# A change to a kernel

A Trainium2 kernel in Tile. Each change is traced through the code before it is run; then its result is given, and at the end why.

## The inputs

From the reference program:

~~~python
D_MODEL = 1024
BATCH = 1
SEQ = 512
DEPTH = 2
N_MIXERS = 2
N_SSD_LAYERS = (DEPTH + 1) // 2
N_HGRN_LAYERS = DEPTH // 2
SSD_EXPAND = 2
SSD_D_INNER = SSD_EXPAND * D_MODEL
SSD_HEAD_DIM = 64
SSD_N_HEADS = SSD_D_INNER // SSD_HEAD_DIM
SSD_N_GROUPS = 4
SSD_HEADS_PER_GROUP = SSD_N_HEADS // SSD_N_GROUPS
SSD_D_STATE = 128
SSD_CONV_WIDTH = 4
SSD_CHUNK = 128
SSD_BC_DIM = SSD_N_GROUPS * SSD_D_STATE
SSD_CONV_DIM = SSD_D_INNER + 2 * SSD_BC_DIM
SSD_IN_DIM = SSD_D_INNER + SSD_CONV_DIM + SSD_N_HEADS
HGRN_EXPAND = 128
HGRN_N_HEADS = D_MODEL // HGRN_EXPAND
HGRN_HEAD_V = D_MODEL // HGRN_N_HEADS
HGRN_CHUNK = 64
HGRN_IN_DIM = 4 * D_MODEL
D_FF = 4 * D_MODEL
PLE_DIM = 256
DEEPNORM_ALPHA = (2.0 * DEPTH) ** 0.25
DEEPNORM_BETA = (8.0 * DEPTH) ** -0.25
LN_EPS = 1e-5
RMS_EPS = 1e-5
kernel_name = "hybrid_ssd_hgrn2_deepnorm_trunk"
~~~

The reference program's inputs, by name, type and shape:

~~~text
x: float32 [1, 512, 1024]
p: float32 [2, 1, 512, 256]
ssd_w_in: float32 [1, 1024, 5152]
ssd_conv_w: float32 [1, 4, 3072]
ssd_conv_b: float32 [1, 3072]
ssd_dt_bias: float32 [1, 32]
ssd_a_log: float32 [1, 32]
ssd_d: float32 [1, 32]
ssd_norm_w: float32 [1, 2048]
ssd_w_out: float32 [1, 2048, 1024]
hgrn_w_in: float32 [1, 1024, 4096]
hgrn_lower_bounds: float32 [1, 1024]
hgrn_norm_w: float32 [1, 128]
hgrn_w_out: float32 [1, 1024, 1024]
ln_g: float32 [2, 2, 1024]
ln_b: float32 [2, 2, 1024]
mlp_w1: float32 [2, 1024, 4096]
mlp_w2: float32 [2, 4096, 1024]
ple_w_proj: float32 [2, 256, 1024]
ple_w_gate: float32 [2, 1024, 1024]
~~~

## The kernel

This version passes the check below. Parts that the changes do not touch are left out, as marked.

~~~python
from contextlib import ExitStack
import numpy as np
import concourse.bass as bass
from concourse import mybir
from concourse._compat import with_exitstack
F32 = mybir.dt.float32
F32R = mybir.dt.float32r
U8 = mybir.dt.uint8
AF = mybir.ActivationFunctionType
ALU = mybir.AluOpType
PSUM = bass.MemoryType.PSUM
P = 128
T = 512
NCH = 4
D = 1024
DI = 2048
NG = 4
FF = 4096
PLE = 256
ALPHA = 4.0 ** 0.25
EPS = 1e-5
LEAD = 100
RAWS = 3
FIRST = 1000
SOON = 40
TURN = 200
PERIODS = ("TTTTTTTT",) + 3 * ("TTQTQTQTQTQTQTQ",) + ("QQQQQQQ",)
SUMS = (150, 300, 300, 300)
JOBS = "q0 q1 v0 q2 q3 g0 q4 q5 v1 q6 q7 g1 o".split()
LEADIN = 6.0
GAPS = (6.0, 12.0, 9.0, 9.0), (11.0, 10.0, 10.0, 10.0), (12.0, 11.0, 11.0, 11.0), (10.0, 9.0, 5.0, 4.0), (4.0, 4.0, 5.0, 0.0)
CONSTS = dict(ident=P, triu=P, eps=1, convw=96, convb=24, dskip=16, snw=16, dtc=2, hlb=8, hnw=1)
@with_exitstack
def trunk(ctx: ExitStack, tc, a):
    nc = tc.nc
    pool = lambda name, bufs, **kw: ctx.enter_context(tc.tile_pool(name=name, bufs=bufs, **kw))
    cpool = pool("consts", 1)
    raws = pool("raws", RAWS)
    whip = pool("whip", 6)
    wlop = pool("wlop", 6)
    b8 = pool("b8", 9)
    accp = pool("accp", 1)
    w4 = pool("w4", 2)
    sm = pool("sm", 2)
    pad = pool("pad", 1)
    psj = pool("psj", 4, space=PSUM)
    pst = pool("pst", 1, space=PSUM)
    psy = pool("psy", 1, space=PSUM)
    psm = pool("psm", 1, space=PSUM)
    uid = [0]
    def nm(s):
        uid[0] += 1
        return f"{s}_{uid[0]}"
    def mk(p, shape, tag, dt=F32, **kw):
        return p.tile(list(shape), dt, tag=tag, name=nm(tag), **kw)
    def f32(t):
        return t.bitcast(F32)
    two = dict(cv=2, cm=2, cbm=2, pv=2)
    mlp = dict(r=8, blk=2, sg=2)
    bufs = dict(ssd=dict(two, xs=3, sz=3, btok=2, xdt=2, xw=2, ecs=2, ss=2), mlp0=mlp, hgrn=dict(qx=2, f=2, k=4, qo=2, qt=4, xc=2, gg=2, tot=4, sc=2, scd=2, btok=2), mlp1=mlp)
    phase = []
    def begin(name):
        if phase:
            phase[1].__exit__(None, None, None)
            phase.clear()
        phase.append(tc.tile_pool(name=name, bufs=1, reuse_waits="tile"))
        phase.append(phase[0].__enter__())
        phase.reverse()
        phase.append(bufs[name])
    def tmp(tag, shape, dt=F32):
        return mk(phase[0], shape, tag, dt, bufs=phase[2].get(tag, 1))
    def bank(p, tag):
        return mk(p, [P, T], tag)
    def bc(ap, axis, n):
        v = ap.unsqueeze(axis)
        shape = list(v.shape)
        shape[axis] = n
        return v.to_broadcast(shape)
    def unit(src, lead=LEAD):
        n = src.shape[1]
        with tc.high_priority(offset=lead):
            raw = mk(raws, [P, 1024], "raw")
            nc.sync.dma_start(raw[:, :n], src)
        return split(raw[:, :n], lead)
    def split(f, lead=LEAD):
        n = f.shape[1]
        with tc.high_priority(offset=lead):
            hi = mk(whip, [P, 1024], "whi", F32R)
            nc.scalar.copy(hi[:, :n], f)
            lo = mk(wlop, [P, 1024], "wlo", F32R)
            nc.vector.tensor_sub(lo[:, :n], f, f32(hi[:, :n]))
        return hi, lo
    def mm3(out, sh, sl, mh, ml, start, stop, **kw):
        nc.tensor.matmul(out, sh, mh, start=start, stop=False, **kw)
        nc.tensor.matmul(out, sh, ml, start=False, stop=False, **kw)
        nc.tensor.matmul(out, sl, mh, start=False, stop=stop, **kw)
    class Split:
        def __init__(self, n):
            self.hi = [mk(b8, [P, 4, T], "b8", F32R) for _ in range((n + 3) // 4)]
            self.lo = [mk(b8, [P, 4, T], "b8", F32R) for _ in range((n + 3) // 4)]
        def h(self, k, sl=slice(0, T)):
            return self.hi[k // 4][:, k % 4, sl]
        def l(self, k, sl=slice(0, T)):
            return self.lo[k // 4][:, k % 4, sl]
    def project(src, xs, ps, m=P, tok=slice(0, T)):
        hi, lo = src
        for k in range(8):
            c = slice(k * m, (k + 1) * m)
            mm3(ps[:m, tok], hi[:, c], lo[:, c], xs.h(k, tok), xs.l(k, tok), k == 0, k == 7)
    nc.gpsimd.memset(mk(pad, [P, 16], "pad"), 0.0)
    begin("ssd")
    acc = mk(accp, [P, NCH, D], "acc")
    zero = tmp("y", [P, P])
    with tc.high_priority(offset=FIRST + 100):
        nc.vector.memset(zero, 0.0)
        rest = bank(psm, "pm")
# ... lines 117 to 119 left out
    early = [(mk(whip, [P, 4, 256], "whi", F32R), mk(wlop, [P, 4, 256], "wlo", F32R)) for _ in range(2)]
    with tc.high_priority(offset=FIRST):
        slots = [acc[:, k, 0:768] for k in range(4)]
        slots += [mk(w4, [P, 2, T], "ab"[k % 2]).rearrange("p a t -> p (a t)")[:, 0:768] for k in range(4)]
        for k in range(8):
            nc.sync.dma_start(slots[k], a["xw"][k])
            if k == 3:
                dtw = mk(raws, [P, 1024], "raw")
                nc.sync.dma_start(dtw[:, :256], a["wdt"])
        for k in range(8):
            hi, lo = (v[:, k % 4, :] for v in early[k // 4])
            x, w = slots[k][:, 0:T], slots[k][:, T:768]
            nc.scalar.copy(x_s.h(k), x)
            if k == 0:
                nc.vector.tensor_copy(hi, w)
            else:
                nc.scalar.copy(hi, w)
            nc.vector.tensor_sub(lo, w, f32(hi))
            nc.vector.tensor_sub(x_s.l(k), x, f32(x_s.h(k)))
    cst = mk(cpool, [P, sum(CONSTS.values())], "cst")
    nc.sync.dma_start(cst, a["cst"])
    cols, at = {}, 0
    for name, n in CONSTS.items():
# ... lines 143 to 152 left out
    def ln_params(i):
        g = mk(w4, [P, D], "a")
        b = mk(w4, [P, D], "b")
        nc.sync.dma_start(g, a["ln"][2 * i : 2 * i + 1, :].to_broadcast([P, D]))
        nc.sync.dma_start(b, a["ln"][2 * i + 1 : 2 * i + 2, :].to_broadcast([P, D]))
        return g, b
    def layer_norm(c, gb, sums, junk):
# ... lines 160 to 182 left out
    def transpose_split(src, dst, c):
# ... lines 184 to 189 left out
        for q, pt in enumerate(pts):
            v = pt.rearrange("p (j t) -> p j t", j=4)
            h = dst.hi[q][:, :, sl]
            with tc.high_priority(offset=TURN):
                nc.scalar.copy(h, v)
                nc.vector.tensor_sub(dst.lo[q][:, :, sl], v, f32(h))
    def out_part(units, n, xs, c, h, first, scale, last=False, sums=None):
        sl = slice(c * P, (c + 1) * P)
        ps = bank(psj, "pj")
        for k in range(n):
            hi, lo = units[k // 2]
            ks = slice((k % 2) * 512, (k % 2 + 1) * 512)
            mm3(ps, xs.h(k, sl), xs.l(k, sl), hi[:, ks], lo[:, ks], k == 0, k == n - 1)
        d = acc[:, c, h * 512 : (h + 1) * 512]
        with tc.high_priority(offset=SOON if last else 0):
            if scale is not None:
                nc.vector.scalar_tensor_tensor(d, ps, scale[:, c : c + 1], d, ALU.mult, ALU.add)
            elif sums is not None:
                nc.vector.tensor_tensor_reduce(d, ps, d, 1.0, 0.0, ALU.add, ALU.add, sums[:, c, h : h + 1])
            elif first:
                nc.vector.scalar_tensor_tensor(d, d, ALPHA, ps, ALU.mult, ALU.add)
            else:
                nc.vector.tensor_add(d, ps, d)
    def out_project(w, xs, first, after=None, turned=None, sums=None, scale=None):
        if after is not None:
            units = [unit(w[i]) for i in range(4)]
            for c in range(NCH):
                for h in range(2):
                    out_part(units[2 * h : 2 * h + 2], 4, xs, c, h, first, scale, True, sums)
                after(c)
                turned(c)
        else:
            for h in range(2):
                units = [unit(w[2 * h + i]) for i in range(2)]
                for c in range(NCH):
                    out_part(units, 4, xs, c, h, first, scale)
    def norm(i, junk=lambda: tmp("sg", [P, T])):
        gb = ln_params(i)
        h_s = Split(8)
        sums = mk(sm, [P, NCH, 2], "lnsum") if i else None
        def chunk(c):
            with tc.high_priority(offset=SOON if c < 2 or i % 2 == 0 else 0):
                layer_norm(c, gb, sums, junk)
        return h_s, chunk, lambda c: transpose_split(acc[:, c, :], h_s, c), sums
    def half_blocks(blk, z0, z1, p):
        ks = slice(2 * p, 2 * p + 2)
        a11, a12, a21, a22 = z0[:, :, 256:], z1[:, :, 256:], z0[:, :, :256], z1[:, :, :256]
        def put(name, f):
            hi, lo = blk[name][:, 0, ks, :], blk[name][:, 1, ks, :]
            nc.scalar.copy(hi, f)
            nc.vector.tensor_sub(lo, f, f32(hi))
        put("a11", a11)
        put("a22", a22)
        nc.vector.tensor_add(a22, a21, a22)
        put("a12", a12)
        nc.vector.tensor_sub(a21, a11, a21)
        nc.vector.tensor_sub(a11, a22, a11)
        nc.vector.tensor_sub(a12, a12, a11)
        put("s2", a11)
        put("s3", a21)
        put("s1", a22)
        put("s4", a12)
    def weight_sums(w, lead):
        t = [[None, None] for _ in range(4)]
        def load(i, u, src):
            t[i][u] = tmp("r", [P, 1024])
            nc.sync.dma_start(t[i][u], src)
        with tc.high_priority(offset=lead):
            for u in range(2):
                load(0, u, w[0][1][u])
                load(2, u, w[1][1][u])
                nc.vector.tensor_sub(t[2][u], t[2][u], t[0][u])
                load(1, u, w[0][0][u])
                nc.vector.tensor_sub(t[0][u], t[0][u], t[1][u])
                nc.vector.tensor_add(t[1][u], t[2][u], t[1][u])
            for u in range(2):
                load(3, u, w[1][0][u])
                nc.vector.tensor_sub(t[3][u], t[3][u], t[1][u])
        return t
    def block_product(w, blk, lead, first, after=None, turns=None, sums=None):
        t1, t2, t3, t4 = weight_sums(w, lead)
        seen = set() if first else {(i, j) for i in range(2) for j in range(2)}
        banks = {}
        def product(x, f, name, start, i, j, turns=None):
            us = [split(v) if f in (t1, t2, t3, t4) else unit(v) for v in f]
            if start:
                banks[name] = [bank(psy, "py%d" % c) if name == "x" else bank(psj, "pj") for c in range(2)]
            t = blk[x]
            for c in range(2):
                ps = banks[name][c]
                sl = slice(c * P, (c + 1) * P)
                for k in range(4):
                    hi, lo = us[k // 2]
                    ks = slice((k % 2) * 512, (k % 2 + 1) * 512)
                    w_ = hi[:, ks], lo[:, ks]
                    mm3(ps, t[:, 0, k, sl], t[:, 1, k, sl], *w_, start and k == 0, k == 3, skip_group_check=True)
                    if turns and (c, k) == (0, 3):
                        turns()
                d = acc[:, 2 - 2 * i + c, j * 512 : (j + 1) * 512]
                with tc.high_priority(offset=SOON if after else 0):
                    if after and f in (w[1][0], t1, t4, w[1][1]):
                        nc.vector.tensor_tensor_reduce(
                            d, ps, d, 1.0, 0.0, ALU.add, ALU.add, sums[:, 2 - 2 * i + c, j : j + 1]
                        )
                    elif (i, j) in seen:
                        nc.vector.tensor_add(d, ps, d)
                    else:
                        nc.vector.scalar_tensor_tensor(d, d, ALPHA, ps, ALU.mult, ALU.add)
            seen.add((i, j))
        p1 = lambda: product("a11", w[0][0], "x", True, 0, 0)
        p2 = lambda: product("a12", w[1][0], "z", True, 0, 0)
        p6 = lambda: product("s2", t2, "x", False, 1, 0)
        p7 = lambda: product("s3", t3, "y", True, 1, 1)
        p5 = lambda: product("s1", t1, "x", False, 1, 1)
        p4 = lambda: product("a22", t4, "y", False, 1, 0)
        p3 = lambda: product("s4", w[1][1], "x", False, 0, 1, turns)
        for f in (p1, p7, p6, p4, p5, p2, p3) if after else (p1, p2, p6, p7, p5, p4, p3):
            f()
            if after and f is p5:
                after(0), after(1)
            if after and f is p3:
                after(2), after(3)
            yield
    def mlp_and_gate(layer, h_s, last):
        w1, w2 = a[f"w1_{layer}"], a[f"w2_{layer}"]
        blocks = {}
        def hidden(g):
            names = ("a11", "a12", "a22", "s1", "s2", "s3", "s4")
            blocks[g] = {
                n: tmp("blk", [P, 2, 4, 256], F32R) if n in ("s3", "s4") else mk(b8, [P, 2, 4, 256], "b8", F32R)
                for n in names
            }
            for p in range(2):
                tiles = [4 * (2 * g + r) + 2 * p + i for r in range(2) for i in range(2)]
                us = []
                if g == p == 0:
                    for m in tiles:
                        us.append((unit(w1[m]), bank(psj, "pj")))
                        project(us[-1][0], h_s, us[-1][1], tok=slice(0, 256))
                zs = []
                for r in range(2):
                    z = mk(w4, [P, 2, T], "ab"[r])
                    for i in range(2):
                        if us:
                            u, ps = us[2 * r + i]
                            project(u, h_s, ps, tok=slice(256, 512))
                        else:
                            ps = bank(psj, "pj")
                            project(unit(w1[tiles[2 * r + i]]), h_s, ps)
                        nc.scalar.activation(z[:, i], ps, AF.Relu)
                        if i == 1:
                            nc.scalar.activation(z, z, AF.Square)
                            zs.append(z)
                            if r == 1:
                                half_blocks(blocks[g], *zs, p)
                        yield
        for g, period in enumerate(PERIODS):
            if g < 4:
                tiles = hidden(g)
            if g > 0:
                if g == 4:
                    h_s, after, turned, sums = norm(2 * layer + 1)
                    p_s = (mk(w4, [P, 2, T], "a", F32R), mk(w4, [P, 2, T], "b", F32R))
                    praw = mk(raws, [P, 1024], "raw")
                    nc.sync.dma_start(praw, a[f"pT_{layer}"].rearrange("p k t -> p (k t)"))
                    praw = praw.rearrange("p (k t) -> p k t", k=2)
                    nc.scalar.copy(p_s[0], praw)
                    nc.vector.tensor_sub(p_s[1], praw, f32(p_s[0]))
                w = [[[w2[8 * g - 8 + 4 * i + 2 * j + u] for u in range(2)] for j in range(2)] for i in range(2)]
                products = block_product(w, blocks.pop(g - 1), SUMS[g - 1], g == 1, *((after, lambda: turned(0), sums) if g == 4 else ()))
            for op in period:
                next(tiles if op == "T" else products)
        x_n = None if last else Split(8)
        late = []
        def turn(h, c):
            sl = slice(c * P, (c + 1) * P)
            pt = bank(pst, "pt")
            for j in range(4):
                nc.tensor.transpose(pt[:, j * P : (j + 1) * P], acc[:, c, h * 512 + j * P : h * 512 + (j + 1) * P], ident)
            v = pt.rearrange("p (j t) -> p j t", j=4)
            hh = x_n.hi[h][:, :, sl]
            nc.scalar.copy(hh, v)
            nc.vector.tensor_sub(x_n.lo[h][:, :, sl], v, f32(hh))
        pps = {}
        def proj(c, pu):
            pp = pps[c] = bank(*((psj, "pj") if c > 1 and pps else (psy, "py%d" % (c % 2))))
            for k in range(2):
                ks = slice(k * 512, (k + 1) * 512)
                mm3(pp, p_s[0][:, k, c * P : (c + 1) * P], p_s[1][:, k, c * P : (c + 1) * P], pu[0][:, ks], pu[1][:, ks], k == 0, k == 1)
        for h in range(2):
            pu = unit(a[f"wp_{layer}"][h])
            gu = [unit(a[f"wg_{layer}"][4 * h + j]) for j in range(4)]
            for c in range(NCH):
                sl = slice(c * P, (c + 1) * P)
                if h == c == 0:
                    for i in range(NCH):
                        proj(i, pu)
                        if i == 1:
                            turned(1)
                if h == 1:
                    proj(c, pu)
                pp = pps.pop(c)
                pg = bank(psj, "pj")
                sg = tmp("sg", [P, T])
                parts = 2 if last and h == 1 and c == NCH - 1 else 1
                for i in range(parts):
                    n = 512 // parts
                    if i:
                        pg = bank(psj, "pj")
                    cs = slice(i * n, (i + 1) * n)
                    for k in range(8):
                        ks = slice((k % 2) * 512 + i * n, (k % 2) * 512 + (i + 1) * n)
                        mh, ml = gu[k // 2][0][:, ks], gu[k // 2][1][:, ks]
                        mm3(pg[:, cs], h_s.h(k, sl), h_s.l(k, sl), mh, ml, k == 0, k == 7)
                        if h == 0 and c < 2 and k == 2:
                            turned(c + 2)
                    nc.scalar.activation(sg[:, cs], pg[:, cs], AF.Sigmoid)
                    nc.vector.tensor_mul(sg[:, cs], pp[:, cs], sg[:, cs])
                    fs = slice(h * 512 + i * n, h * 512 + (i + 1) * n)
                    d = acc[:, c, fs]
                    nc.vector.tensor_add(d, sg[:, cs], d)
                    if last:
                        nc.sync.dma_start(a["out"][c * P : (c + 1) * P, fs], d)
                while late:
                    late.pop(0)()
                if not last:
                    late.append(lambda h=h, c=c: turn(h, c))
        return x_n, late
    ps = bank(psj, "pj")
    first = [bank(psy, "py0"), bank(psy, "py1")]
    for k in range(8):
        if k == 6:
            for i in range(8):
                for c in range(NCH):
                    nc.tensor.matmul(
                        ps[32 * c : 32 * c + 32, 0:P],
                        dtw[:, 32 * i : 32 * i + 32],
                        slots[i][:, c * P : (c + 1) * P],
                        start=i == 0,
                        stop=i == 7,
                        skip_group_check=True,
                    )
        parts = [tuple(v[:, k % 4, i * P : (i + 1) * P] for v in early[k // 4]) for i in range(2)]
        if k == 0:
            for out, (hi, lo) in zip(first, parts):
                nc.tensor.matmul(out, hi, x_s.h(0), start=True, stop=False)
            for out, (hi, lo) in zip(first, parts):
                nc.tensor.matmul(out, lo, x_s.h(0), start=False, stop=False)
            for out, (hi, lo) in zip(first, parts):
                nc.tensor.matmul(out, hi, x_s.l(0), start=False, stop=False)
        else:
            for out, (hi, lo) in zip(first, parts):
                mm3(out, hi, lo, x_s.h(k), x_s.l(k), False, k == 7)
    row = lambda tag: tmp(tag, [P, P])
    dtb, alog = dtc[:, 0:1], dtc[:, 1:2]
    pre = ps[:, 0:P]
    ab = row("xs")
    nc.scalar.activation(ab, pre, AF.Abs, bias=dtb)
    nc.scalar.activation(ab, ab, AF.Exp, scale=-1.0)
    vb = row("sz")
    nc.vector.tensor_scalar(vb, pre, dtb, 0.0, ALU.add, ALU.max)
    up = row("cv")
    nc.vector.tensor_scalar_add(up, ab, 1.0)
    r1 = row("cbm")
    nc.vector.scalar_tensor_tensor(r1, up, -1.0, ab, ALU.add, ALU.subtract)
    ru = row("cbm")
    nc.vector.reciprocal(ru, up)
    nc.vector.tensor_mul(r1, r1, ru)
    nc.scalar.activation(up, up, AF.Ln)
    nc.vector.tensor_sub(up, up, r1)
    dt = row("xdt")
    nc.vector.tensor_add(dt, vb, up)
    ea = mk(cpool, [P, 1], "ea")
    nc.scalar.activation(ea, alog, AF.Exp)
    da = row("xs")
    nc.vector.tensor_scalar(da, dt, ea, -1.0, ALU.mult, ALU.mult)
    cs = row("y")
    nc.vector.tensor_tensor_scan(cs, ones_l, da, 0.0, ALU.mult, ALU.add)
    csd = a["csd"]
    for c in range(NCH):
        nc.sync.dma_start(csd[:, c * P : (c + 1) * P], cs[32 * c : 32 * c + 32, :])
    wt = row("sz")
    nc.scalar.activation(wt, cs, AF.Exp, scale=-1.0, bias=cs[:, P - 1 : P])
    nc.vector.tensor_mul(wt, wt, dt)
    def dt_tail():
        pt = bank(psm, "pm")
        for i, src in enumerate((dt, wt, cs)):
            nc.tensor.transpose(pt[:, i * P : (i + 1) * P], src, ident)
        t = mk(cpool, [P, 3, NCH, 32], "toks")
        nc.vector.tensor_copy(t, pt[:, : 3 * P].rearrange("p (i c h) -> p i c h", i=3, c=NCH))
        return [t[:, i] for i in range(3)]
    def conv_silu(ps, i, out):
        cv = tmp("cv", [P, T])
        nc.scalar.activation(cv, ps, AF.Identity, scale=convw[:, i, 3:4], bias=convb[:, i : i + 1])
        for k in range(3):
            d = 3 - k
            nc.vector.scalar_tensor_tensor(cv[:, d:], ps[:, : T - d], convw[:, i, k : k + 1], cv[:, d:], ALU.mult, ALU.add)
        nc.scalar.activation(out, cv, AF.Silu)
    wssd = a["wssd"]
    def projected(i):
        if i < 2:
            return first[i]
        ps = bank(psj, "pj")
        project(unit(wssd[i - 2]), x_s, ps)
        return ps
    def bc_group(g):
        bcm = []
        for which in range(2):
            ps = projected(10 * g + which)
            t = tmp(("bm", "cm")[which], [P, T])
            conv_silu(ps, 16 + 4 * which + g, t)
            bcm.append(t)
        return bcm
    def bc_prep(bcm, pt, spare):
        bm, cm = bcm
        for c in range(3):
            nc.tensor.transpose(pt[:, c * P : (c + 1) * P], bm[:, c * P : (c + 1) * P], ident)
        btok = tmp("btok", [P, 3, P])
        nc.scalar.copy(btok, pt[:, : 3 * P].rearrange("p (c n) -> p c n", c=3))
        pc = bank(psy, spare)
        for c in range(NCH):
            sl = slice(c * P, (c + 1) * P)
            nc.tensor.matmul(pc[:, sl], bm[:, sl], cm[:, sl], start=True, stop=True)
        cbm = tmp("cbm", [P, T])
        nc.vector.tensor_mul(
            cbm.rearrange("p (c l) -> p c l", c=NCH), pc.rearrange("p (c l) -> p c l", c=NCH), bc(triu, 1, NCH)
        )
        return btok, cbm, cm
    toks = []
    prep, live, decay = {}, {}, {}
    def x_part(j):
        ps = projected(10 * (j // 4) + 2 + 2 * (j % 4))
        xs = tmp("xs", [P, T])
        conv_silu(ps, j, xs)
        live[j] = [xs]
    def z_part(j):
        ps = projected(10 * (j // 4) + 3 + 2 * (j % 4))
        sz = tmp("sz", [P, T])
        nc.scalar.activation(sz, ps, AF.Silu)
        live[j].append(sz)
    def load_decay(j):
        csb = mk(w4, [P, 2, T], "a")
        nc.sync.dma_start(csb, bass.AP(tensor=csd.tensor, offset=csd.offset + 2 * j * T, ap=[[0, P], [T, 2], [1, T]]))
        decay[j] = csb
    def turn_x(j, pt):
        dt_tok, w_tok, cs_tok = toks
        xs = live[j][0]
        for c in range(NCH):
            nc.tensor.transpose(pt[:, c * P : (c + 1) * P], xs[:, c * P : (c + 1) * P], ident)
        hs = slice(2 * j, 2 * j + 2)
        ptv = pt.rearrange("p (c h q) -> p c h q", c=NCH, h=2)
        xw = tmp("xw", [P, 3, 2, 64])
        nc.vector.tensor_mul(xw, ptv[:, 0:3], bc(w_tok[:, 0:3, hs], 3, 64))
        xdt = tmp("xdt", [P, NCH, 2, 64])
        nc.vector.tensor_mul(xdt, ptv, bc(dt_tok[:, :, hs], 3, 64))
        live[j] += [xw, xdt]
    def decays(j):
        dt_tok, w_tok, cs_tok = toks
        csb = decay.pop(j)
        btok, cbm, cm = prep[j // 4]
        cd = mk(sm, [P, 2, NCH], "cd")
        nc.scalar.activation(cd, csb.rearrange("p h (c l) -> p h c l", c=NCH)[:, :, :, P - 1], AF.Exp)
        m = mk(w4, [P, 2, T], "b")
        for r in range(2):
            for c in range(NCH):
# ... lines 555 to 564 left out
    def states(j):
# ... lines 566 to 573 left out
        stv = pst_[:, : 3 * P].rearrange("p (c h q) -> p c h q", c=3, h=2)
        with tc.high_priority(offset=LEAD + SOON):
            nc.vector.tensor_copy(pv[:, 0], stv[:, 0])
            for c in range(1, 3):
                nc.vector.tensor_mul(pv[:, c], pv[:, c - 1], bc(cd[:, :, c], 2, 64))
                nc.vector.tensor_add(pv[:, c], stv[:, c], pv[:, c])
        live[j].append(pv)
    def mixed(j):
        xs, sz, xw, xdt, cd, m, ecs, pv = live.pop(j)
        yd = bank(psy, "py%d" % (j % 2))
        for c in range(NCH):
            sl = slice(c * P, (c + 1) * P)
# ... lines 586 to 613 left out
    def rms_group(g, pr):
        for c in range(NCH):
            for r in range(0, P, 64):
                nc.tensor.matmul(
                    pr[r : r + 64, 64 * c : 64 * c + 64], ss[g][:, c * P + r : c * P + r + 64], ones_s, start=True, stop=True
                )
        ri = mk(sm, [P, NCH], "ri")
        nc.scalar.activation(ri, pr[:, : 64 * NCH].rearrange("p (c n) -> p c n", c=NCH)[:, :, 0], AF.Sqrt, bias=eps)
        nc.vector.reciprocal(ri, ri)
        return ri
    def pieces(g, ri):
        for h in range(2):
            units = [unit(a["wso"][4 * g + 2 * h + i]) for i in range(2)]
            for c in range(NCH):
                out_part(units, 4, ys[g], c, h, False, ri)
                yield
    outs = iter(())
    bcm = {}
    with tc.manual_schedule(engines={mybir.EngineType.PE}):
        for j in range(17):
            if j < 16:
# ... lines 635 to 641 left out
            if j == 4:
                nc.sync.dma_start(acc, a["x"])
                for c in range(NCH):
                    nc.vector.tensor_scalar(acc[:, c, :], acc[:, c, :], ALPHA, None, ALU.mult)
            if j == 1:
                z_part(1)
                prep[0] = bc_prep(bcm[0], bank(pst, "pt"), "py0")
                toks.extend(dt_tail())
                turn_x(0, bank(psy, "py1"))
                decays(0)
                continue
# ... lines 653 to 665 left out
            done = mixed(j - 2)
            if j % 4 == 2 and j > 2:
                outs = pieces(j // 4 - 1, rms_group(j // 4 - 1, bank(psy, "py1")))
            finish(j - 2, *done)
            if j < 16:
# ... lines 671 to 686 left out
    maskf = tmp("mf", [P, 32])
    nc.sync.dma_start(maskf, a["masks"][:, 0:32])
    masks = tmp("mu", [P, 112], U8)
    raw_masks = tmp("tot", [P, 256])
    nc.sync.dma_start(raw_masks[:, 0:112], a["masks"][:, 32:])
    nc.vector.tensor_copy(masks, raw_masks[:, 0:112])
    full = [tmp("sc", [P, NCH, P]) for _ in range(2)]
# ... lines 694 to 705 left out
    def gated(i, which, by_chunk=False):
        name = "vg"[which]
        pair = [mk(w4, [P, NCH, 256], "ab"[which]) for _ in range(2 - i)]
        if i:
            if which == 0:
                made["last"] = mk(b8, [P, 2, NCH, 256], "b8")
            pair.append(made["last"][:, which])
        ps = {}
        def part(c, j, un):
            if j == 0:
                ps[c] = bank(psj, "pj")
            sl = slice(c * P, (c + 1) * P)
            for k in range(2):
                hi, lo = (v[:, k * 512 : (k + 1) * 512] for v in un)
                mm3(ps[c], x_s.h(2 * j + k, sl), x_s.l(2 * j + k, sl), hi, lo, j == k == 0, j == 3 and k == 1)
                yield 0.68
            if j == 3:
                for t, half in zip(pair, (0, 256)):
                    nc.scalar.activation(t[:, c, :], ps[c][:, half : half + 256], AF.Silu if which else AF.Copy)
        source = lambda j: unit(a["whvg"][8 * i + 4 * which + j])
        if by_chunk:
            units = [source(j) for j in range(4)]
# ... lines 728 to 736 left out
    def qf(h):
        ps = []
        for w in range(2):
            hi, lo = unit(a["whq"][2 * h + w])
            ps.append(bank(psj, "pj"))
            for k in range(8):
                c = slice(k * P, (k + 1) * P)
                mm3(ps[w], hi[:, c], lo[:, c], x_s.h(k), x_s.l(k), k == 0, k == 7)
                yield 0.68
            if w == 0:
                q = tmp("qx", [P, 32, 40])
                nc.scalar.copy(
                    q[:, :, 0:16].rearrange("p n (r j) -> p n r j", r=4), ps[0].rearrange("p (n j r) -> p n r j", n=32, r=4)
                )
# ... lines 751 to 754 left out
        nc.scalar.activation(kk, ps[1], AF.Sigmoid, scale=-1.0)
        nc.scalar.activation(kk, kk, AF.Copy, scale=lbc[:, h : h + 1])
        made["q", h] = q, f, kk
    def out0():
        for h in range(2):
            units = [unit(a["who"][2 * h + i]) for i in range(2)]
            for c in range(NCH):
                sl = slice(c * P, (c + 1) * P)
                ps = bank(psj, "pj")
                for k in range(4):
                    hi, lo = units[k // 2]
                    ks = slice((k % 2) * 512, (k % 2 + 1) * 512)
                    mm3(ps, halves[0].h(k, sl), halves[0].l(k, sl), hi[:, ks], lo[:, ks], k == 0, k == 3)
                    yield 0.68
                d = acc[:, c, h * 512 : (h + 1) * 512]
                nc.vector.scalar_tensor_tensor(d, d, ALPHA, ps, ALU.mult, ALU.add)
    def background():
        values = gated(0, 0, True)
        for _ in range(8):
            yield next(values)
        for f in late:
            f()
        for job in JOBS:
            i = int(job[1:] or 0)
            if job == "v0":
                yield from values
                continue
            yield from out0() if job == "o" else qf(i) if job[0] == "q" else gated(i, "vg".index(job[0]))
# ... lines 783 to 785 left out
    def need(*key):
        while key not in made:
            next(bg)
        return made[key]
    def fill(n):
        credit[0] += n
        while credit[0] > 0:
            n = next(bg, None)
            if n is None:
                return
            credit[0] -= n
    vec = nc.vector
    R = range(2)
    def scores(n):
        q, f, kk = zip(*(need("q", 2 * n + r) for r in R))
        own = lambda: [bank(psy, "py%d" % r) for r in R]
        groups = lambda t: t.rearrange("p (n j r) -> p n r j", n=32, r=4)
        rj = lambda t, r: t.rearrange("p n (r j) -> p n r j", r=r)
# ... lines 804 to 810 left out
        def blocks(ps, base, n, moving):
            for r in R:
                for c in range(NCH):
                    for b in range(4):
                        ts = slice(128 * c + 32 * b, 128 * c + 32 * b + 32)
                        nc.tensor.matmul(
                            ps[r][32 * b : 32 * b + 32, base + n * c : base + n * c + n],
                            kk[r][:, ts],
                            moving(r, 4 * c + b),
                            start=True,
                            stop=True,
                        )
        def choose(view, at, psv):
            n = view.shape[3]
            m = masks[:, at : at + 8 * n].rearrange("p (g a b) -> p g a b", g=2, a=n)
            vec.copy_predicated(view, bc(m, 1, NCH), psv)
# ... lines 827 to 863 left out
        for r in R:
            out = qt[r].rearrange("p (n j u) -> p n j u", n=32, j=4)
            nc.scalar.copy(out[:, :, 0, :], q4[r][:, :, 0:4])
            vec.tensor_mul(out[:, :, 1, :], q4[r][:, :, 4:8], bc(tq[r][:, :, 0], 2, 4))
            vec.tensor_mul(
# ... lines 869 to 919 left out
        for r in R:
# ... lines 921 to 926 left out
            vec.tensor_mul(kv[:, :, 2, :], kv[:, :, 2, :], bc(t[:, :, 3], 2, 32))
            tot.append(tots[r][:, 176:180])
            vec.tensor_mul(tot[r], t[:, :, 0], g[:, :, 0])
        for r in R:
# ... lines 931 to 933 left out
        for r in R:
            for b in range(3):
                to = slice(32 * b, 32 * b + 32)
                nc.scalar.copy(full[r][to, :, 32 * b + 32 :], pc[r][tile(r, b), :, 32 * b + 32 :])
        made["tail", n] = kk, qt, tot, small
        yield
    def tail(n):
# ... lines 941 to 945 left out
        for r in R:
            for c in range(3):
                nc.tensor.transpose(pt[r][:, c * P : (c + 1) * P], kk[r][:, c * P : (c + 1) * P], ident)
            nc.scalar.copy(kt[r], pt[r][:, : 3 * P].rearrange("p (c k) -> p c k", c=3))
        for r in R:
            for b in range(4):
                to = slice(32 * b, 32 * b + 32)
                nc.scalar.copy(full[r][to, :, to], small[r][to])
        yield
        v, sg = need("v", n), need("g", n)
        pss = spare()
        sv = [tmp("xc", [P, 3, P]) for r in R]
        for r in R:
            for c in range(3):
                nc.tensor.matmul(
                    pss[r][:, c * P : (c + 1) * P], kt[r][:, c, :], v[:, c, r * P : (r + 1) * P], start=True, stop=True
                )
            nc.scalar.copy(sv[r][:, 0], pss[r][:, 0:P])
            for c in range(1, 3):
                vec.scalar_tensor_tensor(
# ... lines 966 to 986 left out
        for r in R:
            vs = slice(r * P, (r + 1) * P)
            for c in range(NCH):
                vec.scalar_tensor_tensor(
                    o[r][:, c, :], po[r][:, c * P : (c + 1) * P], ri[:, r, c : c + 1], sg[:, c, vs], ALU.mult, ALU.mult
                )
        yield
        pt = spare()
        for r in R:
            i = (2 * n + r) % 4
            for c in range(NCH):
                nc.tensor.transpose(pt[r][:, c * P : (c + 1) * P], o[r][:, c, :], ident)
            nc.scalar.activation(s.h(i), pt[r], AF.Copy, scale=hnw[:, 0:1])
            vec.scalar_tensor_tensor(s.l(i), pt[r], hnw[:, 0:1], f32(s.h(i)), ALU.mult, ALU.subtract)
        yield
    halves = []
    with tc.manual_schedule(engines={mybir.EngineType.PE}):
        need("q", 1)
        old = iter(())
        for n, gaps in enumerate(GAPS):
            new = iter(())
            if n < 4:
                if n % 2 == 0:
                    halves.append(Split(4))
                new = scores(n)
                next(new)
            if n == 0:
                fill(LEADIN)
            for i, amount in enumerate(gaps):
                next(old, None)
                next(new, None)
                fill(amount)
            old = tail(n) if n < 4 else None
        for _ in bg:
            pass
    h_s, *after = norm(2, lambda: tmp("qo", [P, 32, 28]).rearrange("p a b -> p (a b)")[:, :T])
    out_project(a["who"][4:8], halves[1], False, *after)
    begin("mlp1")
    mlp_and_gate(1, h_s, True)
    phase[1].__exit__(None, None, None)
def _masks():
    s = np.arange(P)[:, None] % 32
    n, j, r = np.unravel_index(np.arange(32), (2, 4, 4))
    by_r = np.lexsort((j, r, n)).reshape(2, 16)
    out = [s == l for l in by_r]
    for back in range(1, 4):
        for l in by_r:
            l = l[4 * back :]
            out.append(s == l - back)
    for back in range(1, 4):
        for g in range(2):
            l = 16 * g + np.arange(4 * back, 16)
            out.append(s // 4 == l // 4 - back)
    out.append((s < 16) & (np.arange(16) >= 0))
    return np.concatenate(out, axis=1).astype(np.float32)
def _tiles_m(w):
    k, m = w.shape
    return np.ascontiguousarray(w.reshape(k // P, P, m // P, P).transpose(2, 1, 0, 3)).reshape(m // P, P, k)
def _tiles_g(w):
    k = w.shape[0]
    v = w.reshape(k // 512, 2, 2, P, 2, 512).transpose(0, 4, 1, 3, 2, 5)
    return np.ascontiguousarray(v).reshape(k // 128, P, D)
def _tiles_h(w):
    k = w.shape[0]
    v = w.reshape(k // 256, 2, P, 2, 512).transpose(3, 0, 2, 1, 4)
    return np.ascontiguousarray(v).reshape(k // 128, P, D)
def _cols(v):
    return np.ascontiguousarray(v.reshape(-1, P).T)
def _rows(v):
    return np.ascontiguousarray(v.reshape(-1, P, v.shape[1]).transpose(1, 0, 2))
def kernel(**inputs):
    import concourse.bacc as _bacc
    import concourse.tile as _tile
    from concourse.bass_utils import run_bass_kernel_spmd as _run
    g = {k: np.asarray(v) for k, v in inputs.items()}
    f = np.float32
    x = g["x"][0]
    w = g["ssd_w_in"][0]
    wz, wx, wbc, wdt = w[:, :DI], w[:, DI : 2 * DI], w[:, 2 * DI : 2 * DI + D], w[:, 2 * DI + D :]
    tz, tx, tbc = _tiles_m(wz), _tiles_m(wx), _tiles_m(wbc)
    order = []
    for i in range(4):
        order += [tbc[i], tbc[4 + i]]
        for j in range(4 * i, 4 * i + 4):
            order += [tx[j], tz[j]]
    early = np.concatenate([_rows(x.T)] + [t.reshape(P, 8, P) for t in order[:2]], axis=2)
    wh = g["hgrn_w_in"][0]
    hq, hf, hv, hg = (wh[:, i * D : (i + 1) * D] for i in range(4))
    tq, tf = _tiles_m(hq), _tiles_m(hf)
    cw = g["ssd_conv_w"][0]
    dtc = np.tile(np.stack([g["ssd_dt_bias"][0], g["ssd_a_log"][0]], axis=1), (4, 1))
    consts = {
        "ident": np.eye(P, dtype=f),
        "triu": np.triu(np.ones((P, P), f)),
        "eps": np.full((P, 1), EPS, f),
        "convw": np.ascontiguousarray(cw.T.reshape(24, P, 4).transpose(1, 0, 2)).reshape(P, 96),
        "convb": _cols(g["ssd_conv_b"][0]),
        "dskip": _cols(np.repeat(g["ssd_d"][0], 64)),
        "snw": _cols(g["ssd_norm_w"][0]),
        "dtc": dtc,
        "hlb": _cols(g["hgrn_lower_bounds"][0]),
        "hnw": g["hgrn_norm_w"][0].reshape(P, 1),
    }
    lng, lnb = g["ln_g"].reshape(4, D), g["ln_b"].reshape(4, D)
    arrays = {
        "x": np.ascontiguousarray(x.reshape(NCH, P, D).transpose(1, 0, 2)),
        "xw": early.transpose(1, 0, 2),
        "wdt": np.ascontiguousarray(wdt.reshape(8, P, 32).transpose(1, 0, 2)).reshape(P, 256),
        "wssd": np.stack(order[2:]),
        "wso": _tiles_g(g["ssd_w_out"][0]),
        "whq": np.stack([t[h] for h in range(8) for t in (tq, tf)]),
        "whvg": np.concatenate([_tiles_h(t)[4 * i : 4 * i + 4] for i in range(2) for t in (hv, hg)]),
        "who": _tiles_g(g["hgrn_w_out"][0]),
        "cst": np.concatenate([consts[n] for n in CONSTS], axis=1),
        "masks": _masks(),
        "ln": np.stack([v[i] for i in range(4) for v in (lng, lnb)]),
    }
    for i in range(2):
        arrays[f"w1_{i}"] = _tiles_m(g["mlp_w1"][i])
        arrays[f"w2_{i}"] = _tiles_g(g["mlp_w2"][i])
        arrays[f"wp_{i}"] = _tiles_h(g["ple_w_proj"][i])
        arrays[f"wg_{i}"] = _tiles_h(g["ple_w_gate"][i])
        arrays[f"pT_{i}"] = _rows(g["p"][i, 0].T)
    nc = _bacc.Bacc("TRN2", target_bir_lowering=False, num_devices=1, dynamic_dma_scratch_size=1024)
    feeds, args = {}, {}
    for name, v in arrays.items():
        v = np.ascontiguousarray(v)
        feeds[f"in_{name}"] = v
        args[name] = nc.dram_tensor(f"in_{name}", v.shape, mybir.dt.from_np(v.dtype), kind="ExternalInput").ap()
    args["csd"] = nc.dram_tensor("csd", (32, T), F32).ap()
    args["out"] = nc.dram_tensor("out_0", (T, D), F32, kind="ExternalOutput").ap()
    with _tile.TileContext(nc) as tc:
        trunk(tc, args)
    r = _run(nc, [feeds], core_ids=[0])
    return r.results[0]["out_0"].reshape(1, T, D)
~~~

## The check

Each version is built for the chip and then run in the instruction-level simulator with its race detector on. The run must end, and the outputs must be finite and agree with the reference within bounds. A version can fail by a data race, a semaphore race, a deadlock, NaN or inf, wrong values, a read of memory that it has not written, or a refusal by the build. The simulator fills memory that was never written with NaN and refuses most reads of bytes that still belong to an earlier tile. Tile gives a tile its slot at its first write; tiles of one tag take their slots in the order in which the code first writes them, while other ready work may be reordered; a deadlock over slots is found when the kernel is built.

## Change 1, to the kernel above

~~~diff
--- before.py
+++ after.py
@@ -310,9 +310,29 @@
             if after and f is p3:
                 after(2), after(3)
             yield
+    def embed(layer):
+        with tc.high_priority(offset=2 * LEAD):
+            p_s = (mk(w4, [P, 2, T], "a", F32R), mk(w4, [P, 2, T], "b", F32R))
+            praw = mk(raws, [P, 1024], "raw")
+            nc.sync.dma_start(praw, a[f"pT_{layer}"].rearrange("p k t -> p (k t)"))
+            praw = praw.rearrange("p (k t) -> p k t", k=2)
+            nc.scalar.copy(p_s[0], praw)
+            nc.vector.tensor_sub(p_s[1], praw, f32(p_s[0]))
+        for h in range(2):
+            pu = unit(a[f"wp_{layer}"][h], 2 * LEAD)
+            out = tmp("blk", [P, NCH, T])
+            for c in range(NCH):
+                pp = bank(psj, "pj")
+                for k in range(2):
+                    ks = slice(k * 512, (k + 1) * 512)
+                    cs = slice(c * P, (c + 1) * P)
+                    mm3(pp, p_s[0][:, k, cs], p_s[1][:, k, cs], pu[0][:, ks], pu[1][:, ks], k == 0, k == 1)
+                nc.scalar.copy(out[:, c], pp)
+            nc.sync.dma_start(a["ple"][layer, h], out.rearrange("p c t -> p (c t)"))
     def mlp_and_gate(layer, h_s, last):
         w1, w2 = a[f"w1_{layer}"], a[f"w2_{layer}"]
         blocks = {}
+        embed(layer)
         def hidden(g):
             names = ("a11", "a12", "a22", "s1", "s2", "s3", "s4")
             blocks[g] = {
@@ -323,15 +343,15 @@
                 tiles = [4 * (2 * g + r) + 2 * p + i for r in range(2) for i in range(2)]
                 us = []
                 if g == p == 0:
-                    for m in tiles:
+                    for m in tiles[:2]:
                         us.append((unit(w1[m]), bank(psj, "pj")))
                         project(us[-1][0], h_s, us[-1][1], tok=slice(0, 256))
                 zs = []
                 for r in range(2):
                     z = mk(w4, [P, 2, T], "ab"[r])
                     for i in range(2):
-                        if us:
-                            u, ps = us[2 * r + i]
+                        if us and r == 0:
+                            u, ps = us[i]
                             project(u, h_s, ps, tok=slice(256, 512))
                         else:
                             ps = bank(psj, "pj")
@@ -349,12 +369,11 @@
             if g > 0:
                 if g == 4:
                     h_s, after, turned, sums = norm(2 * layer + 1)
-                    p_s = (mk(w4, [P, 2, T], "a", F32R), mk(w4, [P, 2, T], "b", F32R))
-                    praw = mk(raws, [P, 1024], "raw")
-                    nc.sync.dma_start(praw, a[f"pT_{layer}"].rearrange("p k t -> p (k t)"))
-                    praw = praw.rearrange("p (k t) -> p k t", k=2)
-                    nc.scalar.copy(p_s[0], praw)
-                    nc.vector.tensor_sub(p_s[1], praw, f32(p_s[0]))
+                    pp = []
+                    for c in range(NCH):
+                        pp.append(tmp("r", [P, 2, T]))
+                        with tc.high_priority(offset=LEAD):
+                            nc.sync.dma_start(pp[c], a["ple"][layer, :, :, c * T : (c + 1) * T].rearrange("h p t -> p h t"))
                 w = [[[w2[8 * g - 8 + 4 * i + 2 * j + u] for u in range(2)] for j in range(2)] for i in range(2)]
                 products = block_product(w, blocks.pop(g - 1), SUMS[g - 1], g == 1, *((after, lambda: turned(0), sums) if g == 4 else ()))
             for op in period:
@@ -370,25 +389,10 @@
             hh = x_n.hi[h][:, :, sl]
             nc.scalar.copy(hh, v)
             nc.vector.tensor_sub(x_n.lo[h][:, :, sl], v, f32(hh))
-        pps = {}
-        def proj(c, pu):
-            pp = pps[c] = bank(*((psj, "pj") if c > 1 and pps else (psy, "py%d" % (c % 2))))
-            for k in range(2):
-                ks = slice(k * 512, (k + 1) * 512)
-                mm3(pp, p_s[0][:, k, c * P : (c + 1) * P], p_s[1][:, k, c * P : (c + 1) * P], pu[0][:, ks], pu[1][:, ks], k == 0, k == 1)
         for h in range(2):
-            pu = unit(a[f"wp_{layer}"][h])
             gu = [unit(a[f"wg_{layer}"][4 * h + j]) for j in range(4)]
             for c in range(NCH):
                 sl = slice(c * P, (c + 1) * P)
-                if h == c == 0:
-                    for i in range(NCH):
-                        proj(i, pu)
-                        if i == 1:
-                            turned(1)
-                if h == 1:
-                    proj(c, pu)
-                pp = pps.pop(c)
                 pg = bank(psj, "pj")
                 sg = tmp("sg", [P, T])
                 parts = 2 if last and h == 1 and c == NCH - 1 else 1
@@ -401,10 +405,10 @@
                         ks = slice((k % 2) * 512 + i * n, (k % 2) * 512 + (i + 1) * n)
                         mh, ml = gu[k // 2][0][:, ks], gu[k // 2][1][:, ks]
                         mm3(pg[:, cs], h_s.h(k, sl), h_s.l(k, sl), mh, ml, k == 0, k == 7)
-                        if h == 0 and c < 2 and k == 2:
-                            turned(c + 2)
+                        if h == 0 and c < 3 and k == 4:
+                            turned(c + 1)
                     nc.scalar.activation(sg[:, cs], pg[:, cs], AF.Sigmoid)
-                    nc.vector.tensor_mul(sg[:, cs], pp[:, cs], sg[:, cs])
+                    nc.vector.tensor_mul(sg[:, cs], pp[c][:, h, cs], sg[:, cs])
                     fs = slice(h * 512 + i * n, h * 512 + (i + 1) * n)
                     d = acc[:, c, fs]
                     nc.vector.tensor_add(d, sg[:, cs], d)
@@ -1113,6 +1117,7 @@
         v = np.ascontiguousarray(v)
         feeds[f"in_{name}"] = v
         args[name] = nc.dram_tensor(f"in_{name}", v.shape, mybir.dt.from_np(v.dtype), kind="ExternalInput").ap()
+    args["ple"] = nc.dram_tensor("ple", (2, 2, P, NCH * T), F32).ap()
     args["csd"] = nc.dram_tensor("csd", (32, T), F32).ap()
     args["out"] = nc.dram_tensor("out_0", (T, D), F32, kind="ExternalOutput").ap()
     with _tile.TileContext(nc) as tc:
~~~

### Trace

1. The hunks in order.
 - `embed(layer)` is new and is called at the top of `mlp_and_gate`. It touches w4 "a"/"b", raws, whi/wlo, tag "blk", psj "pj" and DRAM `a["ple"]`.
 - In `hidden`, the g == p == 0 case opens two early banks instead of four.
 - At g == 4, `p_s` and `praw` go. Four `tmp("r", [P, 2, T])` tiles, filled by DMA from `ple`, come in.
 - `proj`, `pps` and `pu` go, and with them the gate's use of py0/py1 and one psj bank.
 - `turned` is now called for c < 3 at k == 4 with argument c + 1. The multiply reads `pp[c][:, h, cs]`.
 - `args["ple"]` becomes a DRAM tensor (2, 2, 128, 2048) F32.
 - The line `mlp = dict(r=8, blk=2, sg=2)` is outside every hunk.

2. `embed`, shapes. `p_s[0][:, k, cs]` is [128, 128] F32R. `pu[0][:, ks]` is [128, 512] F32R. `pp` is one 2 KiB bank. `out` is [P, 4, 512], 8 KiB per partition, the same size as blk's [P, 2, 4, 256]. `nc.scalar.copy(out[:, c], pp)` reads PSUM and writes SBUF, both open to ScalarE. `a["ple"][layer, h]` is [128, 2048] and matches `out` flattened. These are legal.

3. `embed`, who writes `ple` before the read? `ple[layer, h, p, c*512 + t]` receives token c*128 + p, column h*512 + t. The read `a["ple"][layer, :, :, c*T:(c+1)*T].rearrange("h p t -> p h t")` gives `pp[c][p, h, t]`, that same element. Both h rows are stored in full before any load in program order, and both go through `nc.sync.dma_start` on one tracked DRAM tensor, so Tile's dependency adds a wait. The index mapping closes.

4. `embed`, slots of "blk". The two `out` tiles are released when their store DMAs finish. `hidden(0)` then writes s3 and s4 in the same two slots. Nothing in the store depends on `hidden`, so this closes.

5. `hidden`, first trip. `tiles[:2]` holds m = 0 and 1, and `us` has two entries. For r == 0, `us[i]` supplies the second token half. For r == 1, the else branch projects tiles[2] and tiles[3] over all 512 tokens. All four tiles get both token halves, so this closes.

6. The g == 4 block: how many "r" slots are live at once? The question arises because `weight_sums` also uses this tag: `t[i][u] = tmp("r", [P, 1024])` for i in 0..3 and u in 0..1, eight tiles. `tmp` passes `bufs=phase[2].get(tag, 1)`, which is 8. The old code held no "r" tile beyond one call's eight. The new code adds four `pp` tiles of 4 KiB each, the same size and the same slots.

7. Order of first writes. The `pp` loop runs at g == 4 before `products = block_product(...)`. `block_product` is a generator, so its `weight_sums` runs at the first Q of "QQQQQQQ", after the `pp` DMAs. The g == 3 period has seven Q, so its products have all been emitted and its eight "r" tiles come free as their splits finish. In tag order the four `pp` tiles therefore come first.

8. When is `pp` released? Its only reader is `nc.vector.tensor_mul(sg[:, cs], pp[c][:, h, cs], sg[:, cs])` in the gate. Even `pp[0]` needs its h == 1 trip. The sigmoid there needs `h_s`, which is turned from `acc` after layer norm, which follows the g == 4 products that add to that chunk, and the gate itself is written after all seven. For the whole of the g == 4 products, then, four of the eight slots are taken and four remain.

9. Run of `weight_sums` at g == 4. For u = 0 the loads are t[0][0], t[2][0], t[1][0], three slots. For u = 1, t[0][1] takes the fourth. The next, t[2][1], must wait for a release. Can one come?
 - t[2][0] has been read by its own subtraction and by `tensor_add(t[1][u], t[2][u], t[1][u])`. Its last reader is `split(v)` in p7, whose f is t3 = t[2]. The products run p1, p7, p6, p4, p5, p2, p3, so p7's split of t[2][0] comes early and needs only whi/wlo slots.
 - So t[2][0] can go, and t[2][1] gets its slot. This place alone does not stick.

10. The next load, t[1][1], is the sixth. The live tiles are pp[0..3], t[0][0], t[1][0], t[0][1], t[2][1]. Each holder in turn:
 - t[2][1]: `tensor_add(t[1][1], t[2][1], t[1][1])` reads it, and that needs t[1][1] loaded. Held.
 - t[0][1]: `tensor_sub(t[0][1], t[0][1], t[1][1])` needs t[1][1]. Held.
 - t[1][0]: read by `tensor_sub(t[3][0], t[3][0], t[1][0])`. t[3][0] is first written after t[1][1] in the tag's order. Held.
 - t[0][0]: its last reader is the split in p5 (t1 = t[0]). Could that split run early? Its whi tile is first written after p6's whi for t[1][1], since whi tiles keep code order, and p6's split reads t[1][1]. Held.
 - pp[0..3]: released in the gate, after p5's `after(0), after(1)` and p3. p6 and p5 cannot finish without t[1][1]. Held.
 Every one of the eight holders waits on t[1][1], and t[1][1] waits on one of them.

11. Does priority loosen it? `SUMS[3]` gives `weight_sums` offset 300 and the `pp` DMAs offset LEAD = 100. Priority reorders other ready work, but first writes of one tag keep code order, so `pp` precedes t[0][0]. The cycle stands on every schedule, already in mlp0 with layer 0.

12. The gate, briefly. `turned(1)`, `turned(2)`, `turned(3)` fall at c = 0, 1, 2, k == 4, each before the chunk that reads its tokens. `turned(0)` comes from `turns` in p3. `pp[c][:, h, cs]` is SBUF [128, 512], legal for VectorE beside `sg`. Dropping `proj` removes writers of py0/py1 and their waits, with no reader left. Closed.

13. Left out: `layer_norm` and `transpose_split` are partly unseen. The cycle in step 10 uses neither beyond the fact that the gate follows the products.

14. Weighing. `embed`, the DRAM round trip, the early banks and the turn order all close. The "r" tag needs four long-lived tiles plus a set of eight whose sixth load cannot find a slot among eight. This is certain and is met when the kernel is built, before any value is computed. The forecast is a slot deadlock.

Verdict before the run: it deadlocks (chance of passing: 4 in 100).

### Result

The version deadlocked.

~~~text
DeadlockException: Deadlock detected!
Tile raw_989_5890 (needed by I-5891, InstDMACopy from kernel.py::83) is waiting for a slot of tag 'raw' of pool 'raws' (bufs=3); all of that tag's slots are held by raw_978_5844, raw_981_5850, raw_986_5884.
Tile r_937_5628 (needed by I-5629, InstDMACopy from kernel.py::256) is waiting for a slot of tag 'r' of pool 'mlp0' (bufs=8); all of that tag's slots are held by r_928_5606, r_929_5608, r_930_5610, r_931_5612, r_932_5614, r_934_5619, r_935_5623, r_936_5625.
If the tiles on a line above must be live at the same time, raise bufs= for their tag or give some of them another tag.
  line 1123, in kernel: with _tile.TileContext(nc) as tc:
~~~

## Trying a fix

Step 10 found it: r_937 is t[1][1]; r_928 to r_931 are `pp`; r_932, r_934, r_935, r_936 are t[0][0], t[1][0], t[0][1], t[2][1]. The 'raw' line follows from it. `pp` must claim its 'r' slots after all eight weight tiles.

~~~diff
--- before.py
+++ after.py
@@ -370,13 +370,13 @@
                 if g == 4:
                     h_s, after, turned, sums = norm(2 * layer + 1)
-                    pp = []
-                    for c in range(NCH):
-                        pp.append(tmp("r", [P, 2, T]))
-                        with tc.high_priority(offset=LEAD):
-                            nc.sync.dma_start(pp[c], a["ple"][layer, :, :, c * T : (c + 1) * T].rearrange("h p t -> p h t"))
                 w = [[[w2[8 * g - 8 + 4 * i + 2 * j + u] for u in range(2)] for j in range(2)] for i in range(2)]
                 products = block_product(w, blocks.pop(g - 1), SUMS[g - 1], g == 1, *((after, lambda: turned(0), sums) if g == 4 else ()))
             for op in period:
                 next(tiles if op == "T" else products)
+        pp = []
+        for c in range(NCH):
+            pp.append(tmp("r", [P, 2, T]))
+            with tc.high_priority(offset=LEAD):
+                nc.sync.dma_start(pp[c], a["ple"][layer, :, :, c * T : (c + 1) * T].rearrange("h p t -> p h t"))
         x_n = None if last else Split(8)
         late = []
~~~

The last seven products are now written before `pp`, so `weight_sums` has all eight 'r' slots, and their splits free them without any need of the gate. The four `pp` tiles then fit, with no added SBUF. The remaining risk is a second fault hidden by the deadlock: the DRAM round trip through `ple`, or the moved `turned` calls in the gate with unseen PSUM banks. Both appear sound, so a pass is likely. Chance of passing: 85 in 100.

The patched version passed the check.

The pass confirms that the cycle is gone and that the gate still gets the right `ple` values; the patched version was not run on a chip. The patch cures the fault and keeps the change except for the time at which `pp` is loaded: `pp` takes its "r" slots only after the last eight weight tiles, so its loads wait until splits of the g == 4 call have freed slots. Writing `pp` last is one cure and not the only one, although the text before the patch says "must": the message also names a larger `bufs=`, which would need room in SBUF, or another tag. The passing run also covers the moved `turned` calls, but part of `transpose_split`, which they run, is left out above, so the printed code alone does not settle its PSUM banks.

## Why change 1 failed

The rule comes from the check's text: a tile gets its slot at its first write, and tiles of one tag are first written in code order. A slot held by a tile whose last reader stands behind a later tile of the same tag can therefore close a cycle. Before the change the "r" tag held only the eight weight tiles of a call, whose readers all lay in the sums and products themselves.

On a chip. The build stops while the instructions are being ordered, so no program exists and nothing reaches a chip.

The trace in hindsight. The forecast was right. Step 10 decided it, resting on the order in step 7, and the message bears out its count of holders. One detail in step 1 is false: with `psj` chosen when `c > 1 and pps`, the old `proj` took two psj banks at h == 0, for c = 2 and c = 3, not one; nothing in the cycle rests on it. Pool `mlp0` in the message bears out step 11's "already in mlp0 with layer 0". The patched version keeps `embed`, the DRAM round trip through `ple`, the two early banks and the moved `turned` calls, so the check accepts what steps 2 to 5 and 12 closed. The trace did not foresee the `raw` line, which is a second symptom: it went away with the same patch. Step 13 set the left-out lines aside, and the cycle needed none of them.

To carry over. When a change puts long-lived tiles into a tag that other tiles share, and together they outnumber its slots, list the first writes in code order. At each write that finds no free slot, ask of every holder, the long-lived ones included, whether its last reader needs a tile still waiting; if all of them do, it is a deadlock. Here twelve tiles over eight slots deadlock with the four long-lived ones written first and pass with them written last.
